# A change to a kernel

A Trainium2 kernel in Tile for eight cores. Each change is traced through the code before it is run; then its result is given, and at the end why.

## The inputs

From the reference program:

~~~python
D_MODEL = 1024
BATCH = 1
SEQ = 1024
DEPTH = 1
HEAD_DIM = 64
N_Q_HEADS = 8
N_KV_HEADS = 2
Q_PER_KV = N_Q_HEADS // N_KV_HEADS
ATTN_WIDTH = N_Q_HEADS * HEAD_DIM
KV_WIDTH = N_KV_HEADS * HEAD_DIM
WINDOW = 128
BLOCK = 128
N_BUCKETS = 32
MAX_DISTANCE = 128
SSM_HEAD_DIM = 64
SSM_HEADS = 8
SSM_GROUPS = 2
HEADS_PER_GROUP = SSM_HEADS // SSM_GROUPS
SSM_WIDTH = SSM_HEADS * SSM_HEAD_DIM
D_STATE = 128
CONV_K = 4
CHUNK = 128
XBC_WIDTH = SSM_WIDTH + 2 * SSM_GROUPS * D_STATE
MIX_WIDTH = ATTN_WIDTH + SSM_WIDTH
IN_WIDTH = ATTN_WIDTH + 2 * KV_WIDTH + SSM_WIDTH + XBC_WIDTH + SSM_HEADS
D_FF = -(-8 * D_MODEL // (3 * 256)) * 256
EPS = 1e-6
kernel_name = "hymba_swa_sink_ssd_adaln_block"
_first_inputs = setup_float32
_narrow_inputs = setup_float32
~~~

The reference program's inputs, by name, type and shape, before any split over the cores:

~~~text
x: bfloat16 [1, 1024, 1024]
c: bfloat16 [1, 1024]
ada_w: bfloat16 [1, 1024, 6144]
ada_b: bfloat16 [1, 6144]
norm1: bfloat16 [1, 1024]
w_in: bfloat16 [1, 1024, 2312]
conv_w: bfloat16 [1, 4, 1024]
conv_b: bfloat16 [1, 1024]
dt_bias: bfloat16 [1, 8]
A_log: bfloat16 [1, 8]
D_skip: bfloat16 [1, 8]
sinks: bfloat16 [1, 8]
attn_out_norm: bfloat16 [1, 512]
ssm_out_norm: bfloat16 [1, 512]
w_o: bfloat16 [1, 1024, 1024]
norm2: bfloat16 [1, 1024]
w_gate_up: bfloat16 [1, 1024, 5632]
w_down: bfloat16 [1, 2816, 1024]
rel_bias: bfloat16 [32, 8]
final_norm: bfloat16 [1024]
~~~

## The kernel

This version passes the check below. Parts that the changes do not touch are left out, as marked.

~~~python
from contextlib import ExitStack
import ml_dtypes
import numpy as np
from concourse import bass, mybir
from concourse.libnrt import (
    TRN2_NUM_CORES_PER_NODE as NODE,
    PhysicalAddress,
    get_dma_mask_from_physical,
    logical_to_physical_core_id,
)
I32 = mybir.dt.int32
BF, F16, F32 = mybir.dt.bfloat16, mybir.dt.float16, mybir.dt.float32
F = mybir.ActivationFunctionType
A = mybir.AluOpType
AX = mybir.AxisListType.X
EPS = 1e-6
NEG = -1.0e30
ALL8 = ("core_a", "core_b", "hbm")
def input_shard_spec():
    return {
        "c": (None, ALL8),
        "ada_w": (None, ALL8, None),
# ... lines 23 to 31 left out
def _bucket(dist):
    n = np.maximum(dist, 0)
    large = 16 + (np.log(np.maximum(n, 1) / 16) / np.log(128 / 16) * 16).astype(np.int32)
    return np.where(n < 16, n, np.minimum(large, 31)).astype(np.int32)
# ... lines 36 to 50 left out
    flags = np.zeros((8, 128, 16), np.float32)
# ... lines 52 to 60 left out
        flags[r] = row
# ... lines 62 to 65 left out
def _phys(lg, n4):
    return logical_to_physical_core_id(lg, n4, trn_type="TRN2")
# ... lines 68 to 73 left out
        def route(rank, base=base, n4=n4, me=me):
            to = _phys(base + rank, n4)
            pa = PhysicalAddress.from_phys(to)
            return dict(pid=pa.pnc, routing_id=pa.rid, dma_engine_mask=get_dma_mask_from_physical(me, to))
        def incoming(rank, base=base, n4=n4, me=me):
            return bin(get_dma_mask_from_physical(_phys(base + rank, n4), me)).count("1")
        yield r, route, incoming
def kernel(tc, ins, outs):
    nc = tc.nc
    V, S, G, T = nc.vector, nc.scalar, nc.gpsimd, nc.tensor
# ... lines 84 to 89 left out
    ins = {k: v[:] for k, v in ins.items()}
    EXPLN, TANH = "natural_log_exp_and_others", "exp_and_others"
    ET = mybir.EngineType
    es = ExitStack()
    with es:
        cp = es.enter_context(tc.sbuf_pool(name="cp", bufs=1))
        wk = es.enter_context(tc.sbuf_pool(name="wk", bufs=2))
        pp = es.enter_context(tc.psum_pool(name="pp", bufs=8))
        dp = es.enter_context(tc.tile_pool(name="dp", bufs=1, space=bass.MemoryType.DRAM))
        def ps(shape, dt=F32, name="ps"):
            return pp.tile(shape, dt, name=name, tag="b")
        def ct(shape, dt, name, tag=None):
            return cp.tile(shape, dt, name=name, tag=tag or name)
        def after(a, *bs):
            for b in bs:
                tc.add_manual_dep(
                    a.ins,
                    b.ins.name,
                    mybir.DependencyInfo(mybir.DependencyClass.Sync, mybir.DependencyReason.DATA),
                    reason="order",
                )
# ... lines 111 to 140 left out
        nc.scalar.dma_start(out=relb[0:32, :], in_=ins["rel_bias"])
        def ld(dst, src, depth=2, gate=None):
            d = nc.sync.dma_start(out=dst, in_=src)
            if len(queue) >= depth:
                after(d, queue[-depth])
            if gate is not None:
                after(d, gate)
            queue.append(d)
# ... lines 149 to 166 left out
        cbx = ins["conv_b"][0, bass.ds(gpar * 256, 256)].rearrange("(u f) -> u f", u=2)
        cbb = ins["conv_b"][0].rearrange("(s f) -> s f", f=256)[2:4, bass.ds(gpar * 128, 128)]
        G.dma_start(out=prB[16:18, :], in_=cbx)
        G.dma_start(out=prB[18:20, :], in_=cbb)
# ... lines 171 to 173 left out
        slow = mats[:, 384:512]
        kz = ct([128, 2, 384], F16, "kz")
        V.memset(kz[:], 0.0)
        eps = ct([128, 1], F32, "eps")
        V.memset(eps[:], EPS)
        ones1 = ct([1, 128], BF, "ones1")
        V.memset(ones1[:], 1.0)
        ones16 = ct([128, 256], F16, "ones16")
        V.memset(ones16[:], 1.0)
        nhalf = ct([128, 4], F32, "nhalf")
        G.memset(nhalf[:], -0.5)
        onesf = ct([128, 128], F32, "onesf")
        V.memset(onesf[:], 1.0)
        def rstd(dst, ms):
            n = ms.shape[-1]
            l = wk.tile([128, 4], F32, name="lnr")
            S.activation(l[:, 0:n], ms, F.Ln, bias=eps[:])
            S.activation(dst, l[:, 0:n], F.Exp, scale=-0.5)
        def rsq(dst, ms):
            G.tensor_tensor(dst, ms, nhalf[:, 0 : ms.shape[-1]], A.pow)
        def sum_eps(dst, src, wgt, scale=1.0):
            j_ = wk.tile([128, 256], BF, name="sj")
            V.tensor_tensor_reduce(j_[:, 0 : src.shape[-1]], src, wgt, scale, EPS, A.mult, A.add, dst)
        ce = ct([128, 1], F32, "ce")
        cond = ct([128, 1], F16, "cond")
        S.activation(ce[:], c_in[:], F.Exp, scale=-1.0)
        hrow = ct([1, 16], BF, "hrow")
        hnames = ("dt_bias", "A_log", "D_skip", "sinks")
        for n in range(2):
            nc.scalar.dma_start(out=hrow[:, 4 * n : 4 * n + 4], in_=ins[hnames[n]])
        V.tensor_scalar(ce[:], ce[:], 1.0, None, A.add)
        V.reciprocal(ce[:], ce[:])
        V.tensor_tensor(cond[:], ce[:], c_in[:], A.mult)
        kzf = kz[:].rearrange("p e f -> p (e f)")
        def warm(*ns):
            p_ = ps([128, 512], name="warm")
            for n in ns:
                T.matmul(p_[:, 0:n], kzf[:, 0:128], kzf[:, 0:n], start=True, stop=True)
        warm(512, 512, 512)
        pm = ps([128, 16], name="pm")
        for j in range(16):
            T.matmul(pm[:, j : j + 1], ada[:, j * 128 : j * 128 + 128], cond[:], start=True, stop=True)
        pf = ps([4, 384], name="pf")
        T.matmul(pf[:], relb[:], oh[:], start=True, stop=True)
        warm(512, 512, 512, 512)
        prC = ct([12, 128], BF, "prC")
# ... lines 220 to 225 left out
        fdr = dp.tile([4, 384], BF, name="fdr")
        sq = ct([128, 1024], BF, "sq")
        sqv = ct([128, 1024], BF, "sqv", "diag")
        ss = ct([128, 4], F32, "ss")
        rs = ct([128, 3], F32, "rs")
        def square_v(dst, src, acc):
            V.tensor_tensor_reduce(dst, src, src, 1.0 / 1024, 0.0, A.mult, A.add, acc)
        square_v(sqv[:], xt[:, 2, :], ss[:, 2:3])
        V.tensor_copy(fb[:], pf[:])
        G.dma_start(out=fdr[:], in_=fb[:])
        id16 = ct([128, 128], F16, "id16")
        G.tensor_copy(id16[:], ident)
        bias = ct([128, 4, 256], BF, "bias")
        fd = fdr[:]
        win_ap = bass.AP(tensor=fd.tensor, offset=fd.offset + 1, ap=[[1, 128], [384, 4], [1, 256]])
        win = ins["w_in"][0].rearrange("(k p) c -> p k c", p=128)
        wx = ct([128, 8, 512], BF, "wx")
        wq = ct([128, 8, 384], BF, "wq")
        wv = ct([128, 8, 64], BF, "wv")
        wz = ct([128, 8, 260], BF, "wz")
        ld(wx[:, :, 0:256], win[:, :, bass.ds(par * 256 + 1280, 256)], 8, gate=m1_ready)
        flags = ct([128, 16], F32, "flags")
        nc.sync.dma_start(out=flags[:], in_=flags_d[bass.ds(pid, 1), :, :].rearrange("o p f -> (o p) f"))
        ld(wz[:, :, 256:260], win[:, :, bass.ds(par * 4 + 2304, 4)], 8)
        ld(wx[:, :, 256:384], win[:, :, bass.ds(par * 128 + 1792, 128)], 8)
        for n in range(2, 4):
            nc.sync.dma_start(out=hrow[:, 4 * n : 4 * n + 4], in_=ins[hnames[n]])
        ld(mats[:, 128:512], mats_d[:, 128:512], 4)
        ld(wq[:, :, 0:256], win[:, :, bass.ds(par * 256, 256)], 4)
        ld(wq[:, :, 256:320], win[:, :, bass.ds(par * 64 + 512, 64)], 4)
        ld(bias[:], win_ap, 4)
        ld(wx[:, :, 384:512], win[:, :, bass.ds(par * 128 + 2048, 128)], 3)
        ld(ada[:, 2048:4096], ins["ada_w"][0, :, 2048:4096], 3)
        ld(ada[:, 4096:6144], ins["ada_w"][0, :, 4096:6144], 3)
        ld(wv[:], win[:, :, bass.ds(par * 64 + 640, 64)], 3)
        blk = ct([8, 2, 512], BF, "blk")
        wo = ct([128, 4, 1024], BF, "wo")
        wov = ins["w_o"][0]
        def load_mid(gate):
            ld(wz[:, :, 0:256], win[:, :, bass.ds(par * 256 + 768, 256)], 3, gate=gate)
            nc.sync.dma_start(out=prC[0:2, :], in_=row(ins["attn_out_norm"], 2))
            nc.sync.dma_start(out=prC[2:4, :], in_=row(ins["ssm_out_norm"], 2))
            nc.sync.dma_start(out=prC[4:12, :], in_=row(ins["norm2"], 8))
            nc.sync.dma_start(out=blk[:].rearrange("p h f -> p (h f)"), in_=blk_d[:, :])
            for f, o in ((2, 512), (3, 640), (0, 0), (1, 128)):
                ld(wo[:, f, :], wov[bass.ds(par * 256 + o, 128), :], 4)
        wgu_in = ins["w_gate_up"][0].rearrange("(k p) c -> p k c", p=128)
        wg = ct([128, 8, 1408], BF, "wg")
        wu = ct([128, 8, 1408], BF, "wu")
        wd = ct([128, 11, 1024], BF, "wd")
        wdv = ins["w_down"][0].rearrange("(t p) d -> p t d", p=128)
        fnb = ct([128, 1024], BF, "fnb")
        fn_ap = ins["final_norm"]
        late_loads = []
        for o, n in ((0, 256), (256, 256), (512, 448), (960, 448)):
            late_loads.append((wg[:, :, o : o + n], wgu_in[:, :, bass.ds(par * 1408 + o, n)]))
            late_loads.append((wu[:, :, o : o + n], wgu_in[:, :, bass.ds(par * 1408 + 2816 + o, n)]))
        for f in range(0, 11, 3):
            n = min(3, 11 - f)
            late_loads.append((wd[:, f : f + n, :], wdv[:, f : f + n, :]))
        late_loads.append((fnb[:], bass.AP(tensor=fn_ap.tensor, offset=fn_ap.offset, ap=[[0, 128], [1, 1024]])))
        late_loads.reverse()
        def load_more(n, gate=None, depth=2):
            for _ in range(min(n, len(late_loads))):
                dst, src = late_loads.pop()
                ld(dst, src, depth, gate=gate)
                gate = None
        ptp = ps([128, 56], BF, "ptp")
        T.transpose(ptp[:], prA[:], mats[0:56, 0:56])
        ptb = ps([128, 20], BF, "ptb")
        T.transpose(ptb[:], prB[:], mats[0:20, 0:20])
        warm(512, 512, 256)
        S.activation(sq[:], xt[:, 1, :], F.Square, scale=1.0 / 32, accum_out=ss[:, 1:2])
        S.activation(sq[:], xt[:, 0, :], F.Square, scale=1.0 / 32, accum_out=ss[:, 0:1])
        pc = ct([128, 56], F32, "pc")
        V.tensor_copy(pc[:], ptp[:])
        pcb = ct([128, 20], F32, "pcb")
        V.tensor_copy(pcb[:], ptb[:])
        diag = ct([128, 20, 128], BF, "diag")
        def taps(u, e=V):
            for k in range(5):
                c_ = 16 + u if k == 4 else 2 * k + u if u < 2 else 6 + 2 * k + u
                e.tensor_scalar(diag[:, 4 * k + u, :], ident, pcb[:, c_ : c_ + 1], 0.5, A.mult, A.mult)
        mod = ct([128, 48], F32, "mod")
        a1 = ct([128, 8], F32, "a1")
        V.tensor_reduce(mod[:, 0:16], ag1[:].rearrange("p r j -> p j r"), AX, A.add)
        V.tensor_tensor(mod[:, 0:16], mod[:, 0:16], pc[:, 0:16], A.add)
        rstd(rs[:], ss[:, 0:3])
        dgx = ct([128, 3, 128], F16, "dgx")
        for t in (1, 2):
            V.tensor_scalar(dgx[:, t, :], ident, rs[:, t : t + 1], None, A.mult)
        S.activation(dgx[:, 0, :], ident, F.Copy, scale=rs[:, 0:1])
        V.scalar_tensor_tensor(a1[:], mod[:, 8:16], 1.0, pc[:, 48:56], A.add, A.mult)
        triuf = ct([128, 128], F32, "triuf")
        taps(0, G)
        taps(1, G)
        G.tensor_copy(triuf[:], triu)
        taps(2, G)
        hT = ct([128, 8, 384], F16, "hT")
        pxt = []
        for k in range(8):
            p_ = ps([128, 384], name="pxt")
            for t in (1, 2, 0):
                o = t * 128
                T.matmul(p_[:, o : o + 128], xt[:, t, k * 128 : k * 128 + 128], dgx[:, t, :], start=True, stop=True)
            pxt.append(p_)
        for k in range(8):
            if k % 2 == 0:
                V.tensor_scalar(hT[:, k, :], pxt[k][:], a1[:, k : k + 1], mod[:, k : k + 1], A.mult, A.add)
            else:
                S.activation(hT[:, k, :], pxt[k][:], F.Identity, bias=mod[:, k : k + 1], scale=a1[:, k : k + 1])
        def b2(ap):
            return ap.unsqueeze(1).to_broadcast([128, 2, 4])
        def jr(ap):
            return ap.rearrange("p (j r) -> p j r", r=4)
        def b64(ap, n=4):
            return ap.unsqueeze(2).to_broadcast([128, n, 64])
        def hv(ap):
            return ap.rearrange("p (r d) -> p r d", d=64)
        qT = ct([128, 2, 256], F16, "qT")
        at = [{}, {}]
        pk = {}
        def kproj_mm(k0, k1):
            if k0 == 0:
                pk[0] = ps([128, 384], name="pk")
            for k in range(k0, k1):
                T.matmul(pk[0][:], wq[:, k, 256:384], hT[:, k, :], start=k == 0, stop=k == 7)
        def kproj_out():
            S.activation(kz[0:64, 0, :], pk[0][0:64, :], F.Copy)
            S.activation(kz[64:128, 1, :], pk[0][64:128, :], F.Copy)
        def qproj(j):
            pq = [ps([128, 128], name="pq") for _ in range(2)]
            at[j]["pq"] = pq
            for u in range(2):
                for k in range(8):
                    T.matmul(
                        pq[u][:],
                        wq[:, k, u * 128 : u * 128 + 128],
                        hT[:, k, 128 + j * 128 : 256 + j * 128],
                        start=k == 0,
                        stop=k == 7,
                    )
        def qproj_out(j):
            pq = at[j]["pq"]
            for u in range(2):
                S.activation(qT[:, u, j * 128 : j * 128 + 128], pq[u][:], F.Copy, scale=0.125)
        bias0 = ct([128, 4, 256], BF, "bias0")
        sb = ct([128, 4, 256], F32, "sb")
        xbT = ct([128, 4, 264], F16, "xbT")
        px = {}
        def x_mm(u, k):
            T.matmul(px[u][:], wx[:, k, u * 128 : u * 128 + 128], hT[:, k, 125:384], start=k == 0, stop=k == 7)
        def x_out(u, e=V):
            if e is S:
                S.activation(xbT[:, u, 0:3], px[u][:, 0:3], F.Copy, scale=flags[:, 1:2])
                S.activation(xbT[:, u, 3:259], px[u][:, 3:259], F.Copy)
            else:
                V.tensor_scalar(xbT[:, u, 0:3], px[u][:, 0:3], flags[:, 1:2], None, A.mult)
                V.tensor_copy(xbT[:, u, 3:259], px[u][:, 3:259])
        ya = ct([128, 2, 256], F16, "ya")
        ssA = ct([128, 2], F32, "ssA")
        def scores(j):
            a = at[j]
            a["nm"] = wk.tile([128, 4], F32, name="nm")
            a["esk"] = wk.tile([128, 4], F32, name="esk")
            a["rsum"] = wk.tile([128, 4], F32, name="rsum")
            a["s"] = []
            for u in range(2):
                p_ = ps([128, 2, 256], name="pscore")
                a["s"].append(p_)
                for e in range(2):
                    h = 2 * u + e
                    T.matmul(
                        p_[:, e, :],
                        qT[:, u, j * 128 : j * 128 + 128],
                        kz[:, e, j * 128 : j * 128 + 256],
                        start=True,
                        stop=True,
                    )
        def rowmax_u(j, u):
            a = at[j]
            for e in range(2):
                h = 2 * u + e
                b_ = (bias0, bias)[j][:, h, ::-1]
                V.tensor_tensor_reduce(
                    sb[:, h, :], a["s"][u][:, e, :], b_, -1.0, nsnk[:, h : h + 1], A.add, A.min, a["nm"][:, h : h + 1]
                )
        def rowmax_fin(j, u):
            a = at[j]
            h = slice(2 * u, 2 * u + 2)
            V.tensor_tensor(a["esk"][:, h], snk[:, h], a["nm"][:, h], A.add)
        def probs_u(j, u):
            rowmax_u(j, u)
            rowmax_fin(j, u)
            probs(j, 2 * u, 2 * u + 2)
        def probs(j, h0=0, h1=4):
            a = at[j]
            if h0 == 0:
                a["P"] = wk.tile([128, 4, 256], F16, name="Pm", tag="a")
            for h in range(h0, h1):
                S.activation(
                    a["P"][:, h, :],
                    sb[:, h, :],
                    F.Exp,
                    scale=-1.0,
                    bias=a["nm"][:, h : h + 1],
                    accum_out=a["rsum"][:, h : h + 1],
# ... lines 433 to 435 left out
        def ptrans(j):
            a = at[j]
            ppt = ps([128, 4, 128], F16, "ppt")
            ppt2 = ps([128, 4, 128], F16, "ppt")
            for h in range(4):
                for s_ in range(2):
                    T.transpose(
                        (ppt, ppt2)[h // 2][:, 2 * (h % 2) + s_, :], a["P"][:, h, s_ * 128 : s_ * 128 + 128], id16[:]
                    )
            a["ppt"] = ppt, ppt2
        def ptcopy(j):
            a = at[j]
            a["PT"] = wk.tile([128, 8, 128], F16, name="PT", tag="b")
            V.tensor_copy(a["PT"][:, 0:4, :], a["ppt"][0][:])
            S.activation(a["PT"][:, 4:8, :], a["ppt"][1][:], F.Copy)
            V.tensor_tensor(a["rsum"][:], a["rsum"][:], a["esk"][:], A.add)
            V.reciprocal(a["rsum"][:], a["rsum"][:])
        def pvalue(j):
            a = at[j]
            po = ps([128, 4, 64], name="po")
            for h in range(4):
                for s_ in range(2):
                    T.matmul(po[:, h, :], a["PT"][:, 2 * h + s_, :], vt[:, j + s_, :], start=s_ == 0, stop=s_ == 1)
            V.tensor_tensor(hv(ya[:, j, :]), po[:], b64(a["rsum"][:]), A.mult)
            sj = wk.tile([128, 256], BF, name="sj")
            at[j]["ss_ready"] = S.activation(sj[:], ya[:, j, :], F.Square, scale=512 ** -0.5, accum_out=ssA[:, j : j + 1])
            s_ = sem()
            n_ = cc.remote_dma_broadcast_einops(agA[:, j, :], ssA[:, j : j + 1], remote_sem=s_, repeat="R p f -> S p (R f)")
            cc.wait_inc(s_, n_, acquire=[agA[:, j, :]])
        ltd = ct([128, 2, 2, 4, 128], BF, "ltd")
        def decay_ops(j, n0, n1):
            for n in range(n0, n1):
                for hl, r in ((n // 4, n % 4),):
                    d = (dtA, dlo)[hl]
                    sc = d[:, 4 * j + r : 4 * j + r + 1]
                    if j:
                        S.activation(ltd[:, j, hl, r, :], triu, F.Copy, scale=sc)
                    else:
                        G.tensor_scalar(ltd[:, j, hl, r, :], triu, sc, None, A.mult)
        xcT = ct([128, 4, 256], BF, "xcT")
        cv = {}
        def conv_mm(u):
            pcv = ps([128, 256], name="pcv")
            cv[u] = pcv
            T.matmul(pcv[:], diag[:, 16 + u, :], ones16[:], start=True, stop=False)
            for k in (3, 2, 1, 0):
                T.matmul(pcv[:], diag[:, 4 * k + u, :], xbT[:, u, k : k + 256], start=False, stop=k == 0)
        def conv_act(u):
            th = wk.tile([128, 256], F32, name="th", tag="c")
            S.activation(th[:], cv[u][:], F.Tanh)
            V.scalar_tensor_tensor(xcT[:, u, :], th[:], 1.0, cv[u][:], A.add, A.mult)
        def mod2_send():
            pm2 = ps([128, 32], name="pm2")
            for j in range(32):
                T.matmul(pm2[:, j : j + 1], ada[:, 2048 + j * 128 : 2176 + j * 128], cond[:], start=True, stop=True)
            m2 = ct([128, 32], F32, "m2")
            at[0]["m2"] = S.activation(m2[:], pm2[:], F.Copy)
            s_ = sem()
            n2 = cc.remote_dma_broadcast_einops(ag2[:], m2[:], remote_sem=s_, repeat="R p f -> S p R f")
            cc.wait_inc(s_, n2, acquire=[ag2[:]])
        g16 = ct([128, 32], F16, "g16")
        red = ct([128, 2, 32], F32, "red")
        def mod2_recv():
            V.tensor_reduce(red[:, 0, :], ag2[:].rearrange("p r j -> p j r"), AX, A.add)
            G.tensor_tensor(mod[:, 16:48], red[:, 0, :], pc[:, 16:48], A.add)
            G.tensor_copy(g16[:, 0:8], mod[:, 16:24])
        def mod2_rest():
            G.tensor_copy(g16[:, 24:32], mod[:, 24:32])
            G.tensor_scalar(red[:, 1, 0:8], mod[:, 32:40], 1.0, None, A.add)
            G.tensor_tensor(g16[:, 16:24], red[:, 1, 0:8], pcn[:, 4:12], A.mult)
            G.tensor_scalar(g16[:, 8:16], mod[:, 40:48], 0.5, None, A.mult)
        sh8 = ct([8, 128], F16, "sh8")
        def shift_rows():
            pg = ps([8, 128], F16, name="psh")
            T.transpose(pg[:], g16[:, 24:32], id16[:])
            S.activation(sh8[:], pg[:], F.Copy)
        def spread_h(n, hf, dst, later=False):
            pg = ps([128, 512], name="pg")
            for j in range(4):
                c_ = n * 8 + hf * 4 + j
                T.matmul(
                    pg[:, j * 128 : j * 128 + 128],
                    g16[:, c_ : c_ + 1].to_broadcast([128, 128]),
                    id16[:],
                    start=True,
                    stop=True,
                )
            def copy():
                S.activation(dst[:, hf * 512 : hf * 512 + 512], pg[:], F.Copy)
            if later:
                return copy
            copy()
        mid2 = ct([128, 7, 256], BF, "mid2")
        xdt, xdec, Br = mid2[:, 0:2], mid2[:, 2:5], mid2[:, 5].rearrange("p (j f) -> p j f", j=2)
        xr = ct([128, 2, 256], BF, "xr")
        flat2 = lambda ap: ap.rearrange("p j f -> p (j f)")
        zs = ct([128, 2, 256], F32, "zs")
        def zproj(j, pz=None):
            if pz is None:
                pz = ps([128, 256], name="pz")
            for k in range(8):
                T.matmul(pz[:, 0:256], hT[:, k, 128 + j * 128 : 256 + j * 128], wz[:, k, 0:256], start=k == 0, stop=k == 7)
            return pz
        def zsilu(j, src):
            zsilu_s(j, src)
            zsilu_v(j, src)
        def zsilu_s(j, src):
            at[j]["zth"] = wk.tile([128, 256], F16, name="zth")
            S.activation(at[j]["zth"][:], src, F.Tanh, scale=0.5)
        def zsilu_v(j, src):
            th = at[j]["zth"]
            V.scalar_tensor_tensor(zs[:, j, :], th[:], 1.0, src, A.add, A.mult)
        mid = ct([128, 3, 1024], BF, "mid", "wx")
        W = mid[:, 0].rearrange("p (j r f) -> p j r f", j=2, r=4)
        mst = mid[:, 1:3].rearrange("p j f -> p (j f)")[:, 0:1536].rearrange("p (j q f) -> p j q f", j=2, q=3)
        def ssd_mats_mm(j):
            pb = ps([128, 4, 128], name="pb")
            for hl in range(2):
                T.matmul(
                    pb[:].rearrange("p r f -> p (r f)"),
                    slow,
                    ltd[:, j, hl].rearrange("p r f -> p (r f)"),
                    start=hl == 0,
                    stop=hl == 1,
                )
            return pb
        def ssd_mats_exp(j, pb):
            L = wk.tile([128, 4, 128], BF, name="L", tag="b")
            S.activation(L[:], pb[:], F.Exp)
            at[j]["L"] = L
        def ssd_mats(j):
            ssd_mats_exp(j, ssd_mats_mm(j))
        def ssd_cb(j):
            cs = slice(j * 128, j * 128 + 128)
            pcb_ = ps([128, 128], name="pcb")
            T.matmul(pcb_[:], xcT[:, 2, cs], xcT[:, 3, cs], start=True, stop=True)
            at[j]["cb"] = pcb_
        def ssd_w(j):
            cbm = wk.tile([128, 128], BF, name="cbm")
            V.tensor_tensor(cbm[:], at[j]["cb"][:], triu, A.mult)
            V.tensor_tensor(W[:, j], at[j]["L"][:], cbm[:].unsqueeze(1).to_broadcast([128, 4, 128]), A.mult)
        def ssd_y(j):
            py = ps([128, 256], name="py")
            for r in range(4):
                o = slice(r * 64, r * 64 + 64)
                T.matmul(py[:, o], W[:, j, r, :], xdt[:, j, o], start=True, stop=False)
                T.matmul(py[:, o], dI[:, r, :], xr[:, j, o], start=False, stop=True)
            at[j]["py"] = py
        wts = ct([128, 2, 3, 4], F32, "wts")
        De = ct([128, 3, 4], F32, "De")
        agDq = agD[:].rearrange("p (q g) f -> p q g f", g=2)
        fl4 = lambda c_: flags[:, c_ : c_ + 3].unsqueeze(2).to_broadcast([128, 3, 4])
        def carry_weights():
            G.tensor_tensor(De[:], agDq[:, 0:3, bass.ds(gpar, 1), :].rearrange("p q g f -> p q (g f)"), fl4(2), A.mult)
            G.tensor_tensor(De[:], De[:], fl4(5), A.add)
            G.tensor_copy(wts[:, 0], fl4(2))
            G.tensor_tensor(wts[:, 0, 1, :], wts[:, 0, 1, :], De[:, 2, :], A.mult)
            G.tensor_tensor(De[:, 1, :], De[:, 1, :], De[:, 2, :], A.mult)
            G.tensor_tensor(wts[:, 0, 0, :], wts[:, 0, 0, :], De[:, 1, :], A.mult)
            G.tensor_tensor(wts[:, 1], wts[:, 0], cd[:, 0, :].unsqueeze(1).to_broadcast([128, 3, 4]), A.mult)
        yT = ct([128, 2, 4, 128], BF, "yT")
        agTq = agT[:].rearrange("p (q g) f -> p q g f", g=2)
        def carry(j):
            m_ = mst[:, j].rearrange("p q (r d) -> p q r d", d=64)
            src = agTq[:, 0:3, bass.ds(vpar, 1), :].rearrange("p q g (r d) -> p q (g r) d", d=64)
            V.tensor_tensor(m_, src, wts[:, j].unsqueeze(3).to_broadcast([128, 3, 4, 64]), A.mult)
        def state_out(j):
            cs = slice(j * 128, j * 128 + 128)
            pyo = ps([128, 256], name="pyo")
            at[j]["pyo"] = pyo
            if j:
                T.matmul(pyo[:], xcT[:, 3, cs], S0[:], start=True, stop=False)
            for q in range(3):
                T.matmul(pyo[:], xcT[:, 3, cs], mst[:, j, q, :], start=(q == 0 and j == 0), stop=q == 2)
        def mix_gate(j, between=None):
            pyo = at[j]["pyo"]
            yg = wk.tile([128, 256], F32, name="yg", tag="c")
            at[j]["yg"] = yg
            V.tensor_tensor(hv(yg[:]), hv(pyo[:]), b64(ecd[:, 4 * j : 4 * j + 4]), A.mult)
            V.tensor_tensor(yg[:], at[j]["py"][:], yg[:], A.add)
            if between is not None:
                between()
            V.tensor_tensor(yg[:], yg[:], zs[:, j, :], A.mult)
        def attn_stat(j):
            ra = wk.tile([128, 1], F32, name="ra")
            at[j]["ra"] = ra
            sum_eps(ra[:], agA[:, j, :], flags[:, 8:16])
            rsq(ra[:], ra[:])
        def attn_dg(j):
            ra = at[j]["ra"]
            dg = wk.tile([128, 128], F16, name="dg")
            V.tensor_scalar(dg[:], id16[:], ra[:], None, A.mult)
            at[j]["dg"] = dg
        def mix_norm(j, between=None):
            yg = at[j]["yg"]
            rr = wk.tile([128, 1], F32, name="rr")
            sum_eps(rr[:], yg[:], yg[:], 1.0 / 1024)
            rsq(rr[:], rr[:])
            if between is not None:
                between()
            yn = wk.tile([128, 256], F16, name="yns")
            V.tensor_scalar(yn[:], yg[:], rr[:], None, A.mult)
            at[j]["yn"] = yn
        def mix_stat(j):
            yg = at[j]["yg"]
            rab = wk.tile([128, 2], F32, name="rab")
            at[j]["rab"] = rab
            sum_eps(rab[:, 1:2], yg[:], yg[:], 1.0 / 1024)
            sum_eps(rab[:, 0:1], agA[:, j, :], flags[:, 8:16])
            rsq(rab[:], rab[:])
        def mix_apply(j):
            yg, rab = at[j]["yg"], at[j]["rab"]
            yn = wk.tile([128, 256], F16, name="yns")
            V.tensor_scalar(yn[:], yg[:], rab[:, 1:2], None, A.mult)
            at[j]["yn"] = yn
            dg = wk.tile([128, 128], F16, name="dg")
            V.tensor_scalar(dg[:], id16[:], rab[:, 0:1], None, A.mult)
            at[j]["dg"] = dg
        def mix_alloc(j):
            at[j]["pt"] = ps([128, 2, 128], F16, "pty"), ps([128, 2, 128], name="pty")
        def mix_t(j):
            yn, dg = at[j]["yn"], at[j]["dg"]
            pt, pt2 = at[j]["pt"]
            for u in range(2):
                T.transpose(pt[:, u, :], yn[:, u * 128 : u * 128 + 128], id16[:])
            for u in range(2):
                T.matmul(pt2[:, u, :], ya[:, j, u * 128 : u * 128 + 128], dg[:], start=True, stop=True)
            for u in range(2):
                V.tensor_scalar(yT[:, j, 2 + u, :], pt[:, u, :], pcn[:, 2 + u : 3 + u], None, A.mult)
            for u in range(2):
                S.activation(yT[:, j, u, :], pt2[:, u, :], F.Copy, scale=pcn[:, u : u + 1])
        tx_ready = {}
        PARTS = [[(0, 512), (512, 768), (768, 1024)], [(0, 512), (512, 1024)]]
        def w_out_part(j, n):
            lo, hi = PARTS[j][n]
            p_ = ps([128, 512], name="pw")
            v = p_[:, 0 : hi - lo]
            for f in (2, 3, 0, 1):
                T.matmul(v, yT[:, j, f, :], wo[:, f, lo:hi], start=f == 2, stop=f == 1)
            tx_ready[j, n] = V.tensor_tensor(tx[j][:, lo:hi], v, gb[:, 0, lo:hi], A.mult)
            return p_
        def swap(dst, src, cuts):
            ss_ = [sem() for _ in cuts]
            for r, route, incoming in _arms(tc, [ET.Pool]):
                to = route(r ^ 1)
                for s_, (a, b) in zip(ss_, cuts):
                    cc.remote_dma(dst[:, a:b], src[:, a:b], remote_sem=s_, **to)
            for s_, (a, b) in zip(ss_, cuts):
                cc.wait_inc(s_, 16, acquire=[dst[:, a:b]], expected_ns=2000)
# ... lines 685 to 688 left out
        HALVES = [(0, 512), (512, 1024)]
        CUTS = [(0, 512), (512, 832), (832, 1024)]
        def add_own(dst, a, b, lo, hi, e=V):
            e.tensor_tensor(dst[:, lo:hi], a[:, lo:hi], b[:, lo:hi], A.add)
        def shift_start(j):
            fin[j]["pt"] = []
            for hf in range(2):
                pt = ps([128, 4, 128], name="pth")
                if j == 0:
                    T.matmul(pt[:].rearrange("p k f -> p (k f)"), sh8[:], blk[:, hf, :], start=True, stop=False)
                fin[j]["pt"].append(pt)
        hs = [slice(0, 512), slice(512, 1024)]
        def ffn_in(j):
            s2 = wk.tile([128, 3], F32, name="s2")
            x1a = wk.tile([128, 1024], BF, name="x1a", tag="a")
            fin[j]["x1a"] = x1a
            r1 = wk.tile([128, 1], F32, name="r1f")
# ... lines 706 to 717 left out
        def ffn_dg(j):
            dg = wk.tile([128, 128], F16, name="dg")
            V.tensor_scalar(dg[:], id16[:], fin[j]["r1"][:], None, A.mult)
            fin[j]["dg"] = dg
        def ffn_in2(j):
            dg, x1a = fin[j]["dg"], fin[j]["x1a"]
            rows = slice(j * 128, j * 128 + 128)
            for hf in range(2):
                pt = fin[j]["pt"][hf]
                for k_ in range(4):
                    c_ = slice((hf * 4 + k_) * 128, (hf * 4 + k_) * 128 + 128)
                    T.matmul(pt[:, k_, :], x1a[:, c_], dg[:], start=j == 1, stop=j == 1 or k_ == 3)
                if j and not hf:
                    sh = mod[:, 24:28].unsqueeze(2).to_broadcast([128, 4, 128])
                    V.tensor_tensor(h2T[:, 0:4, rows], pt[:], sh, A.add)
                elif j:
                    for k_ in range(4):
                        S.activation(h2T[:, 4 + k_, rows], pt[:, k_, :], F.Identity, bias=mod[:, 28 + k_ : 29 + k_])
                elif hf:
                    V.tensor_copy(h2T[:, 4:8, rows], pt[:])
                else:
                    S.activation(h2T[:, 0:4, rows], pt[:], F.Copy)
        up = {}
        def up_mm(j, i0):
            rows = slice(j * 128, j * 128 + 128)
            pgu = ps([128, 2, 2, 128], name="pgu")
            up[j, i0] = pgu
            for i in range(min(2, 11 - i0)):
                for w_, wt in ((0, wg), (1, wu)):
                    for k in range(8):
                        T.matmul(
                            pgu[:, w_, i, :],
                            wt[:, k, (i0 + i) * 128 : (i0 + i) * 128 + 128],
                            h2T[:, k, rows],
                            start=k == 0,
                            stop=k == 7,
                        )
        def up_act(j, i0):
            rows = slice(j * 128, j * 128 + 128)
            n = min(2, 11 - i0)
            pgu = up[j, i0]
            sg = wk.tile([128, 2, 128], F32, name="sg", tag="c")
            S.activation(sg[:, 0:n, :], pgu[:, 0, 0:n, :], F.Tanh, scale=0.5)
            V.scalar_tensor_tensor(sg[:, 0:n, :], sg[:, 0:n, :], 1.0, pgu[:, 0, 0:n, :], A.add, A.mult)
            V.tensor_tensor(actT[:, i0 : i0 + n, rows], sg[:, 0:n, :], pgu[:, 1, 0:n, :], A.mult)
        def ffn_up(j, i0):
            up_mm(j, i0)
            up_act(j, i0)
        def ffn_down(j, a, b):
            p_ = ps([128, 512], name="pd")
            for f in range(11):
                T.matmul(p_[:, 0 : b - a], actT[:, f, j * 128 : j * 128 + 128], wd[:, f, a:b], start=f == 0, stop=f == 10)
            V.tensor_tensor(td[:, j, a:b], p_[:, 0 : b - a], gb[:, 1, a:b], A.mult)
        def down0_mm(f0, f1):
            for f in range(f0, f1):
                for hf in range(2):
                    T.matmul(down0[hf][:], actT[:, f, 0:128], wd[:, f, hs[hf]], start=f == 0, stop=f == 10)
        def down0_out():
            for hf in range(2):
                V.tensor_tensor(td[:, 0, hs[hf]], down0[hf][:], gb[:, 1, hs[hf]], A.mult)
        def final_start(j, cuts):
            fin[j]["s2"] = wk.tile([128, 4], F32, name="s2")
            fin[j]["xf"] = wk.tile([128, 1024], BF, name="xf", tag="a")
        def final_sum(j, cuts, n):
            a, b = cuts[n]
            V.tensor_tensor(x1[:, j, a:b], x1[:, j, a:b], rx2[:, j, a:b], A.add)
            acc = fin[j]["s2"][:, n : n + 1]
            if b - a < 256:
                square_v(sq[:, a:b], x1[:, j, a:b], acc)
            else:
                S.activation(sq[:, a:b], x1[:, j, a:b], F.Square, scale=1.0 / 32, accum_out=acc)
        def final_scale(j, cuts, n):
            a, b = cuts[n]
            V.tensor_tensor(fin[j]["xf"][:, a:b], x1[:, j, a:b], fnb[:, a:b], A.mult)
        def final(j, cuts, between=None):
            n = len(cuts)
            r1 = wk.tile([128, 1], F32, name="r1f")
            sum_eps(r1[:], fin[j]["s2"][:, 0:n], onesf[:, 0:n])
            if between is not None:
                between()
            rsq(r1[:], r1[:])
            for n_, o in enumerate((vpar * 512, 512 - vpar * 512)):
                V.tensor_scalar(yo[:, j, n_, :], fin[j]["xf"][:, bass.ds(o, 512)], r1[:], None, A.mult)
# ... lines 801 to 816 left out
            px[u] = ps([128, 259], name="px")
        def dt_mm(k):
            for j in range(2):
                T.matmul(
                    pdt[:, 4 * j : 4 * j + 4],
                    hT[:, k, 128 + j * 128 : 256 + j * 128],
                    wz[:, k, 256:260],
                    start=k == 0 and j == 0,
                    stop=k == 7 and j == 1,
                )
        phb = ps([128, 16], name="phb")
        hb = ct([128, 16], F32, "hb")
        steps = [dt_mm, lambda k: x_mm(0, k), lambda k: x_mm(1, k)]
        for s_ in range(8):
            for a, step in enumerate(steps):
# ... lines 832 to 834 left out
            if s_ == 5:
                T.matmul(phb[:], ones1[:], hrow[:], start=True, stop=True)
        V.tensor_copy(hb[:], phb[:])
        dtb, alg, dsk, snk = (hb[:, 4 * n : 4 * n + 4] for n in range(4))
        nsnk = ct([128, 4], F32, "nsnk")
        ea = ct([128, 4], F32, "ea")
        S.activation(ea[:], alg, F.Exp)
        px[2] = ps([128, 259], name="px")
        for k in range(8):
            x_mm(2, k)
        dtr = ct([128, 8], F32, "dtr")
        V.tensor_tensor(jr(dtr[:]), jr(pdt[:]), b2(dtb), A.add)
        ax = ct([128, 8], F32, "ax")
        V.scalar_tensor_tensor(ax[:], dtr[:], -1.0, dtr[:], A.mult, A.max)
        S.activation(ax[:], ax[:], F.Exp, scale=-1.0)
        x_out(0)
        S.activation(ax[:], ax[:], F.Ln, bias=1.0)
        S.preload_act_table_set(TANH)
        x_out(1)
        dt_ = ct([128, 8], F32, "dt_")
        V.scalar_tensor_tensor(dt_[:], dtr[:], 0.0, ax[:], A.max, A.add)
        dtA = ct([128, 8], F32, "dtA")
        V.scalar_tensor_tensor(jr(dtA[:]), jr(dt_[:]), -1.0, b2(ea[:]), A.mult, A.mult)
        conv_mm(0)
        pa = ps([128, 16], name="pa")
        T.matmul(pa[:, 0:8], triuf[:], dtA[:], start=True, stop=True)
        T.matmul(pa[:, 8:16], onesf[:], dtA[:], start=True, stop=True)
        x_out(2)
        acs = ct([128, 16], F32, "acs")
        V.tensor_copy(acs[:], pa[:])
        dec = ct([128, 12], F32, "dec")
        V.tensor_tensor(dec[:, 4:12], acs[:, 8:16], acs[:, 0:8], A.subtract)
        V.tensor_tensor(dec[:, 0:4], dec[:, 4:8], acs[:, 12:16], A.add)
        conv_mm(1)
        ecd = ct([128, 16], F32, "ecd")
        S.activation(ecd[:], acs[:], F.Exp)
        cd = jr(ecd[:, 8:16])
        conv_act(0)
        Dp = ct([128, 4], F32, "Dp")
        V.tensor_tensor(Dp[:], cd[:, 0, :], cd[:, 1, :], A.mult)
# ... lines 875 to 877 left out
        S.activation(dec[:], dec[:], F.Exp)
        V.tensor_copy(wq[:, :, 320:384], wq[:, :, 256:320])
        conv_mm(2)
        conv_act(1)
        dtd = ct([128, 12], F32, "dtd")
        V.tensor_tensor(dtd[:, 0:4], dec[:, 0:4], dt_[:, 0:4], A.mult)
        V.tensor_tensor(dtd[:, 4:8], dec[:, 8:12], dt_[:, 4:8], A.mult)
        conv_act(2)
        dI = ct([128, 4, 128], BF, "dI")
        for r in range(4):
            S.activation(dI[:, r, :], ident, F.Copy, scale=dsk[:, r : r + 1])
        dbf = ct([128, 8], BF, "dbf")
        dlo = ct([128, 8], F32, "dlo")
# ... lines 891 to 895 left out
        for u in range(2):
            for j in range(2):
                T.transpose(ptx[:, j, u * 128 : u * 128 + 128], xcT[:, u, j * 128 : j * 128 + 128], ident)
        px_v = hv(ptx[:].rearrange("p j f -> p (j f)"))
        V.tensor_tensor(hv(flat2(xdec[:, 0:2, :])), px_v, b64(dtd[:, 0:8], 8), A.mult)
        V.tensor_tensor(hv(flat2(xdt)), px_v, b64(dt_[:], 8), A.mult)
        kproj_mm(0, 4)
        ptB = ps([128, 2, 128], BF, "ptB")
        for j in range(2):
            T.transpose(ptB[:, j, :], xcT[:, 2, j * 128 : j * 128 + 128], ident)
        S.activation(Br, ptB[:], F.Copy)
        kproj_mm(4, 8)
        pT = ps([128, 256], name="pT")
        for j in range(2):
# ... lines 910 to 914 left out
        cc.wait_inc(s_, nT, acquire=[agT[:]])
        decay_ops(0, 4, 8)
        carry_weights()
        kproj_out()
        qproj(0)
        qproj_out(0)
        S.activation(xr[:], ptx[:], F.Copy)
        decay_ops(1, 0, 2)
        V.tensor_scalar(nsnk[:], snk, -1.0, None, A.mult)
        V.tensor_scalar(bias0[:, :, 128:256], bias[:, :, 128:256], flags[:, 0:1], None, A.add)
        load_mid(Tm_ready)
        load_more(1, None, 4)
        scores(0)
        taps(3)
        probs_u(0, 0)
        probs_u(0, 1)
        px[3] = ps([128, 259], name="px")
        for k in range(8):
            x_mm(3, k)
        x_out(3)
        mid = ct([128, 3, 1024], BF, "mid", "wx")
        W = mid[:, 0].rearrange("p (j r f) -> p j r f", j=2, r=4)
        mst = mid[:, 1:3].rearrange("p j f -> p (j f)")[:, 0:1536].rearrange("p (j q f) -> p j q f", j=2, q=3)
        carry(0)
        pb = ssd_mats_mm(0)
        vt = ct([128, 3, 64], F16, "vt")
        pv = ps([128, 3, 64], name="pv")
        for t in range(3):
            for k in range(8):
                T.matmul(pv[:, t, :], hT[:, k, t * 128 : t * 128 + 128], wv[:, k, :], start=k == 0, stop=k == 7)
        conv_mm(3)
        conv_act(3)
        ssd_mats_exp(0, pb)
        S.activation(vt[:], pv[:], F.Copy)
        ptrans(0)
        ptcopy(0)
        zproj_out = zproj(0)
        ssd_cb(0)
        ssd_w(0)
        zsilu_s(0, zproj_out[:])
        decay_ops(1, 2, 5)
        pvalue(0)
        state_out(0)
        ssd_y(0)
        mix_gate(0, lambda: zsilu_v(0, zproj_out[:]))
        mod2_send()
        decay_ops(1, 5, 8)
        pn = ps([128, 12], BF, "pn")
        T.transpose(pn[:], prC[:], mats[0:12, 0:12])
        pcn = ct([128, 12], F32, "pcn")
        load_more(3, at[0]["m2"])
        qproj(1)
        qproj_out(1)
        pz1 = zproj(1)
        late = ct([128, 6, 1024], BF, "late", "ada")
        td, yo = late[:, 0:2], late[:, 2:4].rearrange("p j (h f) -> p j h f", h=2)
        a2b = late[:, 4].bitcast(F16)
        tx = {0: late[:, 5], 1: late[:, 3]}
        gb = ct([128, 2, 1024], F16, "gb", "diag")
        mix_stat(0)
        mod2_recv()
        V.tensor_copy(pcn[:], pn[:])
        V.tensor_scalar(pcn[:, 2:4], pcn[:, 2:4], 0.5, None, A.mult)
        V.tensor_tensor(dtd[:, 8:12], dec[:, 4:8], dt_[:, 0:4], A.mult)
        mod2_rest()
        zsilu_s(1, pz1[:])
        mix_apply(0)
        zsilu_v(1, pz1[:])
        mix_alloc(0)
        mix_t(0)
        V.tensor_tensor(hv(xdec[:, 2, :]), hv(xr[:, 0, :]), b64(dtd[:, 8:12]), A.mult)
        carry(1)
        spread_h(0, 0, gb[:, 0])
        spread_h(0, 1, gb[:, 0])
        w_out_part(0, 0)
        shift_rows()
        spread_h(2, 0, a2b)
        w_out_part(0, 1)
        w_out_part(0, 2)
        spread_h(2, 1, a2b)
        swap(rx[:, 0], tx[0], PARTS[0])
        load_more(99, tx_ready[0, 1])
        add_own(xs[0], xt[:, 1], tx[0], *PARTS[0][2], G)
        for lo, hi in PARTS[0][0:2]:
            add_own(xs[0], xt[:, 1], tx[0], lo, hi)
        h2T = ct([128, 8, 256], F16, "h2T", "wq")
        actT = ct([128, 11, 256], BF, "actT", "hT")
        ffn_in(0)
        ssd_mats(1)
        scores(1)
        shift_start(0)
        ffn_dg(0)
        rowmax_u(1, 0)
        pS = ps([128, 256], name="pS")
        T.matmul(pS[:], Br[:, 0, :], xdec[:, 2, :], start=True, stop=True)
        S0 = ct([128, 256], BF, "S0")
        S.activation(S0[:], pS[:], F.Copy)
        ssd_cb(1)
        spread_h(1, 0, gb[:, 1])
        gb1_copy = spread_h(1, 1, gb[:, 1], True)
        ffn_in2(0)
        state_out(1)
        gb1_copy()
        rowmax_fin(1, 0)
        rowmax_u(1, 1)
        rowmax_fin(1, 1)
        probs(1)
        up_mm(0, 0)
        ssd_w(1)
        up_act(0, 0)
        up_mm(0, 2)
        ssd_y(1)
        ptrans(1)
        mix_gate(1)
        up_act(0, 2)
        ptcopy(1)
        up_mm(0, 4)
        pvalue(1)
        mix_norm(1)
        up_act(0, 4)
        up_mm(0, 6)
        up_act(0, 6)
        attn_stat(1)
        attn_dg(1)
        up_mm(0, 8)
        mix_alloc(1)
        mix_t(1)
        up_act(0, 8)
        up_mm(0, 10)
        for n in range(2):
            w_out_part(1, n)
        up_act(0, 10)
        swap(rx[:, 1], tx[1], PARTS[1])
# ... lines 1048 to 1088 left out
~~~

## The check

Each version is built for the chip and then run in the instruction-level simulator with its race detector on. The run must end, and the outputs must be finite and agree with the reference within bounds. A version can fail by a data race, a semaphore race, a deadlock, NaN or inf, wrong values, a read of memory that it has not written, or a refusal by the build. The simulator fills memory that was never written with NaN and refuses most reads of bytes that still belong to an earlier tile. Tile gives a tile its slot at its first write; tiles of one tag take their slots in the order in which the code first writes them, while other ready work may be reordered; a deadlock over slots is found when the kernel is built.

## Change 1, to the kernel above

~~~diff
--- before.py
+++ after.py
@@ -272,7 +272,6 @@
         wgu_in = ins["w_gate_up"][0].rearrange("(k p) c -> p k c", p=128)
         wg = ct([128, 8, 1408], BF, "wg")
         wu = ct([128, 8, 1408], BF, "wu")
-        wd = ct([128, 11, 1024], BF, "wd")
         wdv = ins["w_down"][0].rearrange("(t p) d -> p t d", p=128)
         fnb = ct([128, 1024], BF, "fnb")
         fn_ap = ins["final_norm"]
@@ -280,10 +279,6 @@
         for o, n in ((0, 256), (256, 256), (512, 448), (960, 448)):
             late_loads.append((wg[:, :, o : o + n], wgu_in[:, :, bass.ds(par * 1408 + o, n)]))
             late_loads.append((wu[:, :, o : o + n], wgu_in[:, :, bass.ds(par * 1408 + 2816 + o, n)]))
-        for f in range(0, 11, 3):
-            n = min(3, 11 - f)
-            late_loads.append((wd[:, f : f + n, :], wdv[:, f : f + n, :]))
-        late_loads.append((fnb[:], bass.AP(tensor=fn_ap.tensor, offset=fn_ap.offset, ap=[[0, 128], [1, 1024]])))
         late_loads.reverse()
         def load_more(n, gate=None, depth=2):
             for _ in range(min(n, len(late_loads))):
@@ -345,14 +340,14 @@
         qT = ct([128, 2, 256], F16, "qT")
         at = [{}, {}]
         pk = {}
-        def kproj_mm(k0, k1):
+        def kproj_mm(k0, k1, a=0, b=256):
             if k0 == 0:
-                pk[0] = ps([128, 384], name="pk")
+                pk[a] = ps([128, 256], name="pk")[:, 0 : b - a]
             for k in range(k0, k1):
-                T.matmul(pk[0][:], wq[:, k, 256:384], hT[:, k, :], start=k == 0, stop=k == 7)
-        def kproj_out():
-            S.activation(kz[0:64, 0, :], pk[0][0:64, :], F.Copy)
-            S.activation(kz[64:128, 1, :], pk[0][64:128, :], F.Copy)
+                T.matmul(pk[a], wq[:, k, 256:384], hT[:, k, a:b], start=k == 0, stop=k == 7)
+        def kproj_out(a=0, b=256):
+            S.activation(kz[0:64, 0, a:b], pk[a][0:64, :], F.Copy)
+            S.activation(kz[64:128, 1, a:b], pk[a][64:128, :], F.Copy)
         def qproj(j):
             pq = [ps([128, 128], name="pq") for _ in range(2)]
             at[j]["pq"] = pq
@@ -373,15 +368,13 @@
         sb = ct([128, 4, 256], F32, "sb")
         xbT = ct([128, 4, 264], F16, "xbT")
         px = {}
-        def x_mm(u, k):
-            T.matmul(px[u][:], wx[:, k, u * 128 : u * 128 + 128], hT[:, k, 125:384], start=k == 0, stop=k == 7)
-        def x_out(u, e=V):
-            if e is S:
-                S.activation(xbT[:, u, 0:3], px[u][:, 0:3], F.Copy, scale=flags[:, 1:2])
-                S.activation(xbT[:, u, 3:259], px[u][:, 3:259], F.Copy)
-            else:
+        def x_mm(u, k, a=0, b=259):
+            T.matmul(px[u][:, a:b], wx[:, k, u * 128 : u * 128 + 128], hT[:, k, 125 + a : 125 + b], start=k == 0, stop=k == 7)
+        def x_out(u, a=0, b=259):
+            if a == 0:
                 V.tensor_scalar(xbT[:, u, 0:3], px[u][:, 0:3], flags[:, 1:2], None, A.mult)
-                V.tensor_copy(xbT[:, u, 3:259], px[u][:, 3:259])
+                a = 3
+            V.tensor_copy(xbT[:, u, a:b], px[u][:, a:b])
         ya = ct([128, 2, 256], F16, "ya")
         ssA = ct([128, 2], F32, "ssA")
         def scores(j):
@@ -474,16 +467,16 @@
                         G.tensor_scalar(ltd[:, j, hl, r, :], triu, sc, None, A.mult)
         xcT = ct([128, 4, 256], BF, "xcT")
         cv = {}
-        def conv_mm(u):
-            pcv = ps([128, 256], name="pcv")
+        def conv_mm(u, a=0, b=256):
+            pcv = ps([128, 256], name="pcv")[:, 0 : b - a]
             cv[u] = pcv
-            T.matmul(pcv[:], diag[:, 16 + u, :], ones16[:], start=True, stop=False)
+            T.matmul(pcv, diag[:, 16 + u, :], ones16[:, a:b], start=True, stop=False)
             for k in (3, 2, 1, 0):
-                T.matmul(pcv[:], diag[:, 4 * k + u, :], xbT[:, u, k : k + 256], start=False, stop=k == 0)
-        def conv_act(u):
+                T.matmul(pcv, diag[:, 4 * k + u, :], xbT[:, u, a + k : b + k], start=False, stop=k == 0)
+        def conv_act(u, a=0, b=256):
             th = wk.tile([128, 256], F32, name="th", tag="c")
-            S.activation(th[:], cv[u][:], F.Tanh)
-            V.scalar_tensor_tensor(xcT[:, u, :], th[:], 1.0, cv[u][:], A.add, A.mult)
+            S.activation(th[:, a:b], cv[u], F.Tanh)
+            V.scalar_tensor_tensor(xcT[:, u, a:b], th[:, a:b], 1.0, cv[u], A.add, A.mult)
         def mod2_send():
             pm2 = ps([128, 32], name="pm2")
             for j in range(32):
@@ -545,7 +538,7 @@
         def zsilu_v(j, src):
             th = at[j]["zth"]
             V.scalar_tensor_tensor(zs[:, j, :], th[:], 1.0, src, A.add, A.mult)
-        mid = ct([128, 3, 1024], BF, "mid", "wx")
+        mid = ct([128, 3, 1024], BF, "mid", "wd")
         W = mid[:, 0].rearrange("p (j r f) -> p j r f", j=2, r=4)
         mst = mid[:, 1:3].rearrange("p j f -> p (j f)")[:, 0:1536].rearrange("p (j q f) -> p j q f", j=2, q=3)
         def ssd_mats_mm(j):
@@ -930,22 +923,25 @@
         probs_u(0, 1)
         px[3] = ps([128, 259], name="px")
         for k in range(8):
-            x_mm(3, k)
-        x_out(3)
-        mid = ct([128, 3, 1024], BF, "mid", "wx")
+            x_mm(3, k, 0, 131)
+        x_out(3, 0, 131)
+        mid = ct([128, 3, 1024], BF, "mid", "wd")
         W = mid[:, 0].rearrange("p (j r f) -> p j r f", j=2, r=4)
         mst = mid[:, 1:3].rearrange("p j f -> p (j f)")[:, 0:1536].rearrange("p (j q f) -> p j q f", j=2, q=3)
         carry(0)
         pb = ssd_mats_mm(0)
         vt = ct([128, 3, 64], F16, "vt")
-        pv = ps([128, 3, 64], name="pv")
-        for t in range(3):
-            for k in range(8):
-                T.matmul(pv[:, t, :], hT[:, k, t * 128 : t * 128 + 128], wv[:, k, :], start=k == 0, stop=k == 7)
-        conv_mm(3)
-        conv_act(3)
+        def vproj(t0, t1):
+            pv = ps([128, 3, 64], name="pv")[:, t0:t1, :]
+            for t in range(t0, t1):
+                for k in range(8):
+                    T.matmul(pv[:, t - t0, :], hT[:, k, t * 128 : t * 128 + 128], wv[:, k, :], start=k == 0, stop=k == 7)
+            return pv
+        pv = vproj(0, 2)
+        conv_mm(3, 0, 128)
+        conv_act(3, 0, 128)
         ssd_mats_exp(0, pb)
-        S.activation(vt[:], pv[:], F.Copy)
+        S.activation(vt[:, 0:2, :], pv, F.Copy)
         ptrans(0)
         ptcopy(0)
         zproj_out = zproj(0)
@@ -965,7 +961,13 @@
         load_more(3, at[0]["m2"])
         qproj(1)
         qproj_out(1)
-        pz1 = zproj(1)
+        kproj_mm(0, 8, 256, 384)
+        kproj_out(256, 384)
+        px[3] = ps([128, 259], name="px")
+        for k in range(8):
+            x_mm(3, k, 131, 259)
+        pv = vproj(2, 3)
+        S.activation(vt[:, 2:3, :], pv, F.Copy)
         late = ct([128, 6, 1024], BF, "late", "ada")
         td, yo = late[:, 0:2], late[:, 2:4].rearrange("p j (h f) -> p j h f", h=2)
         a2b = late[:, 4].bitcast(F16)
@@ -977,9 +979,8 @@
         V.tensor_scalar(pcn[:, 2:4], pcn[:, 2:4], 0.5, None, A.mult)
         V.tensor_tensor(dtd[:, 8:12], dec[:, 4:8], dt_[:, 0:4], A.mult)
         mod2_rest()
-        zsilu_s(1, pz1[:])
+        x_out(3, 131, 259)
         mix_apply(0)
-        zsilu_v(1, pz1[:])
         mix_alloc(0)
         mix_t(0)
         V.tensor_tensor(hv(xdec[:, 2, :]), hv(xr[:, 0, :]), b64(dtd[:, 8:12]), A.mult)
@@ -987,10 +988,10 @@
         spread_h(0, 0, gb[:, 0])
         spread_h(0, 1, gb[:, 0])
         w_out_part(0, 0)
+        w_out_part(0, 1)
+        w_out_part(0, 2)
         shift_rows()
         spread_h(2, 0, a2b)
-        w_out_part(0, 1)
-        w_out_part(0, 2)
         spread_h(2, 1, a2b)
         swap(rx[:, 0], tx[0], PARTS[0])
         load_more(99, tx_ready[0, 1])
@@ -1005,16 +1006,20 @@
         shift_start(0)
         ffn_dg(0)
         rowmax_u(1, 0)
+        conv_mm(3, 128, 256)
         pS = ps([128, 256], name="pS")
         T.matmul(pS[:], Br[:, 0, :], xdec[:, 2, :], start=True, stop=True)
         S0 = ct([128, 256], BF, "S0")
         S.activation(S0[:], pS[:], F.Copy)
-        ssd_cb(1)
         spread_h(1, 0, gb[:, 1])
         gb1_copy = spread_h(1, 1, gb[:, 1], True)
+        pz1 = zproj(1)
         ffn_in2(0)
+        conv_act(3, 128, 256)
+        ssd_cb(1)
         state_out(1)
         gb1_copy()
+        zsilu(1, pz1[:])
         rowmax_fin(1, 0)
         rowmax_u(1, 1)
         rowmax_fin(1, 1)
@@ -1024,6 +1029,11 @@
         up_act(0, 0)
         up_mm(0, 2)
         ssd_y(1)
+        wd = ct([128, 11, 1024], BF, "wd")
+        for f in range(0, 11, 3):
+            n = min(3, 11 - f)
+            ld(wd[:, f : f + n, :], wdv[:, f : f + n, :])
+        ld(fnb[:], bass.AP(tensor=fn_ap.tensor, offset=fn_ap.offset, ap=[[0, 128], [1, 1024]]))
         ptrans(1)
         mix_gate(1)
         up_act(0, 2)
~~~

### Trace

1. Hunks in diff order.
 - `wd` allocation and its four load pieces, plus the `fnb` load, leave `late_loads`.
 - `kproj_mm`/`kproj_out` take a column range; `pk` is keyed by `a`; the PSUM tile is 256 wide and sliced.
 - `x_mm`/`x_out` take a range; the `e` argument goes.
 - `conv_mm`/`conv_act` take a range; `cv[u]` is now a sliced AP.
 - `mid` (twice) moves from tag "wx" to tag "wd".
 - `x_mm(3)`, `x_out(3)`, `conv(3)` and the V projection (`vproj`) are split in halves.
 - After `qproj(1)`: second half of K, of `px[3]` and of `vt`; `zproj(1)` leaves this place.
 - `x_out(3, 131, 259)` replaces `zsilu_s(1)`; `zsilu_v(1)` is removed.
 - `w_out_part(0, 1)` and `(0, 2)` move before `shift_rows`.
 - `conv_mm(3, 128, 256)` goes after `rowmax_u(1, 0)`; `zproj(1)`, `conv_act(3, 128, 256)`, `ssd_cb(1)` and `zsilu(1)` are placed around `ffn_in2(0)`.
 - `wd` and its loads, and `fnb`'s load, come after `ssd_y(1)`.

2. K projection. `kproj_mm(0, 4)` and `(4, 8)` use a=0, b=256: `pk[0]` is created at k0=0 and accumulates k=0..7 from `hT[:, k, 0:256]`. `kproj_out()` fills `kz` columns 0:256. `scores(0)` reads `kz[:, e, 0:256]`, all written. The later `kproj_mm(0, 8, 256, 384)` makes `pk[256]` 128 wide, and `kproj_out(256, 384)` fills 256:384. `scores(1)` reads 128:384 and comes later in the code. The copied weights `wq[:, :, 320:384]` precede both. Every column has a writer.

3. Channel block 3. `x_mm(3, k, 0, 131)` reads `hT` 125:256. `x_out(3, 0, 131)` writes `xbT` 0:3 and then, with a=3, 3:131. `conv_mm(3, 0, 128)` at tap k reads k:128+k, at most column 130. The second half writes `px[3]` 131:259 from `hT` 256:384 in a new tile, and only 131:259 is read. `conv_mm(3, 128, 256)` reads 128+k:256+k, at most 258. The last read equals the last written column. The two conv halves write `xcT[:, 3, 0:128]` and `[128:256]`. `ssd_cb(0)` and `state_out(0)` use the first; `ssd_cb(1)` and `state_out(1)` follow `conv_act(3, 128, 256)`.

4. V projection. `vproj(0, 2)` writes `pv[:, 0]` and `pv[:, 1]`. `vproj(2, 3)` slices 2:3 and writes index 2-2=0 of that slice, and `vt[:, 2:3, :]` receives the same shape. `pvalue(0)` reads `vt` 0 and 1; `pvalue(1)` reads 1 and 2. Groups in a bank run one after another, so the Trainium skill's PSUM page, where a `first_mm` clears the bits of the bank and not data, leaves finished sums intact.

5. Is `wx` still alive for `x_mm(3, k, 131, 259)`? Only `mid` took its slot before, and `mid` now has tag "wd". `wq` is taken by `h2T`, first written in `ffn_in2(0)`, after the late K projection. `hT` is taken by `actT`, first written in `up_act(0, 0)`, after `zproj(1)`. Code order is safe for these three.

6. Tag "wd": `mid` (6144 bytes), then `wd` (11*1024*2 = 22528). The old layout had 22528 plus a `wx` slot of 8192, and the new one has the same, so space does not grow. The last reads of `mid` are `mst[:, 1]` in `state_out(1)` and `W[:, 1]` in `ssd_y(1)`, both ahead of the loads in code. The loads wait for that release on SP. Nothing leading to `ssd_y(1)` is queued behind them in the printed lines. `wd` is bound before the printed part ends, and `down0_mm` and `ffn_down` are closures over it; their calls lie in left-out lines.

7. Tag "diag": `sqv`, `diag`, then `gb = ct([128, 2, 1024], F16, "gb", "diag")`, with one buffer. `gb` is first written by the copy in `spread_h(0, 0, gb[:, 0])`. The new `conv_mm(3, 128, 256)` reads `diag` and stands later in the code. The release of `diag` needs all its accessors, so the `gb` copy must wait for that conv. Does the conv in turn wait for `gb`?

8. Data first: the conv needs `xbT` (from `x_out(3, 131, 259)`), `diag` and `ones16`. None of them depends on `gb`. A remaining dependence is its PSUM tile, under tag "b" with 8 slots, first written in code order.

9. Tag "b" tiles from `spread_h(0, 0)` on: pg, pg, pw, pw, pw, psh, pg, pg, pb, pscore, pscore, pth, pth, then pcv. Earlier tiles (`pn`, `pq`, `pk[256]`, `px[3]`, `pv`, `pty`) have readers independent of `gb`.
 - Held until `gb` exists: the first two pg (copied into `gb`) and three pw (their readers multiply by `gb`): 5.
 - psh frees through `sh8`; the two later pg free through `a2b`, whose tag "ada" was last read by `mod2_send`.
 - pb frees through `ssd_mats_exp(1)`. The two pscore free through `rowmax_u(1, 0)` and `rowmax_u(1, 1)`, which need `bias`, `nsnk` and `sb`, not `gb`.
 - The two pth are held until `ffn_in2(0)`, whose chain through `tx` needs `gb`: 7 held.
 - pcv takes the eighth.

 So the conv can run, `diag` is released, and the `gb` copy follows. No cycle is closed by slots, with none to spare. It requires that ready work, `rowmax_u(1, 1)` included, is scheduled ahead of the parked `gb` copy.

10. Does `swap` break that? It stands between the `gb` writers and the conv, and its sends read `tx[0]`. `_arms` is partly left out. It is called with `[ET.Pool]` only, and a conditional's body is one scheduling unit that admits nothing inside. That does not by itself hold PE or Vector work behind it. If the unit closed off earlier scheduling for all engines, the cycle of step 7 would be real. `ffn_in` is also partly left out; one more PSUM tile held in it would take the eighth slot.

11. After pcv: pS frees through `S0`, one pg through `gb[:, 1]`, one pg waits for `gb1_copy`, pz1 for `zsilu(1)`. Once `gb` is written, the five tiles of step 9 free. pcb and pyo wait for `ssd_w(1)` and `mix_gate(1)`, and `zs[:, 1]` is written before `mix_gate(1)`. No knot here.

12. Semaphores: no send or wait is added or removed. New operands are legal: matmul outputs lie in fp32 PSUM inside one bank (259*4 = 1036 bytes), and PSUM is read by Scalar and Vector only. `load_more(99)` now pops four pairs at most, and `wd`'s readers still wait for the loads.

13. Weighing: values, slices and slot lifetimes agree with the printed code. The riskiest access is the late read of `diag` by `conv_mm(3, 128, 256)` behind `gb`'s claim on the slot. It is met by the count of 5 + 2 + 1 = 8 in step 9 with reordering. The forecast is a pass, with a slot deadlock at build as the clear alternative.

Verdict before the run: it passes the check (chance of passing: 53 in 100).

### Result

The version deadlocked.

~~~text
concourse.bass_interp.DeadlockException: Deadlock detected!
Tile gb_781 (needed by I-820, InstActivation from kernel.py::517) is waiting for a slot of tag 'diag' of pool 'cp' (bufs=1); all of that tag's slots are held by diag_253.
Tile pb_2423 (needed by I-2424, InstMatmult from kernel.py::547) is waiting for a slot of tag 'b' of pool 'pp' (bufs=8); all of that tag's slots are held by pg_815, pg_821, pg_848, pg_854, psh_845, pw_827, pw_833, pw_839.
If the tiles on a line above must be live at the same time, raise bufs= for their tag or give some of them another tag.
Core 0, ins I-826, InstActivation from kernel.py::517 deadlocked waiting for instruction I-820, InstActivation from kernel.py::517 to start in instruction I-826
Core 0, ins I-832, InstTensorTensor from kernel.py::668 deadlocked waiting for instruction I-820, InstActivation from kernel.py::517 to complete in instruction I-832
Core 0, ins I-838, InstTensorTensor from kernel.py::668 deadlocked waiting for instruction I-826, InstActivation from kernel.py::517 to complete in instruction I-838
Core 0, ins I-838, InstTensorTensor from kernel.py::668 deadlocked waiting for instruction I-832, InstTensorTensor from kernel.py::668 to start in instruction I-838
Core 0, ins I-844, InstTensorTensor from kernel.py::668 deadlocked waiting for instruction I-838, InstTensorTensor from kernel.py::668 to start in instruction I-844
Core 0, ins I-847, InstActivation from kernel.py::504 deadlocked waiting for instruction I-826, InstActivation from kernel.py::517 to start in instruction I-847
Core 0, ins I-853, InstActivation from kernel.py::517 deadlocked waiting for instruction I-847, InstActivation from kernel.py::504 to start in instruction I-853
Core 0, ins I-859, InstActivation from kernel.py::517 deadlocked waiting for instruction I-853, InstActivation from kernel.py::517 to start in instruction I-859
Core 0, ins I-860, BassTileSwitchBlock from kernel.py::69 deadlocked waiting f
~~~

## Trying a fix

`gb_781` wants tag 'diag', which `diag_253` holds until `conv_mm(3, 128, 256)`, the line the change put after `rowmax_u(1, 0)`, has read the taps. I-820 and I-826 copy `pg_815` and `pg_821` into `gb`; I-832, I-838 and I-844 read `gb` before freeing `pw_827`, `pw_833` and `pw_839`. I-847 waits for I-826 to start, I-853 for I-847, I-859 for I-853, so `psh_845`, `pg_848` and `pg_854` stay held too. That is 2 + 3 + 1 + 2 = 8 slots. `pb_2423` for I-2424 in `ssd_mats_mm(1)` gets none, and the convolution behind it never runs. The message is cut at I-860. One repair is to place the last read of `diag` ahead of the first write of `gb`. Its inputs are complete after `x_out(3, 131, 259)`; moving `conv_act` forward also frees its PSUM tile.

~~~diff
--- before.py
+++ after.py
@@ -981,4 +981,5 @@
         mod2_rest()
         x_out(3, 131, 259)
+        conv_mm(3, 128, 256)
         mix_apply(0)
         mix_alloc(0)
@@ -986,4 +987,5 @@
         V.tensor_tensor(hv(xdec[:, 2, :]), hv(xr[:, 0, :]), b64(dtd[:, 8:12]), A.mult)
         carry(1)
+        conv_act(3, 128, 256)
         spread_h(0, 0, gb[:, 0])
         spread_h(0, 1, gb[:, 0])
@@ -1007,5 +1009,4 @@
         ffn_dg(0)
         rowmax_u(1, 0)
-        conv_mm(3, 128, 256)
         pS = ps([128, 256], name="pS")
         T.matmul(pS[:], Br[:, 0, :], xdec[:, 2, :], start=True, stop=True)
@@ -1016,5 +1017,4 @@
         pz1 = zproj(1)
         ffn_in2(0)
-        conv_act(3, 128, 256)
         ssd_cb(1)
         state_out(1)
~~~

The convolution now needs only `xbT`, `diag` and `ones16`, and both its PSUM tile and `diag` are released before `spread_h(0, 0, gb[:, 0])`. The `gb` copies can then start and the eight tiles drain in order. `pcv` is live beside only the two `pty` tiles, and `th` still precedes every `sg` under tag "c". No space is added. The remaining risk is a second fault behind this one, likely around the late `wd` loads or the left-out end. Chance of passing: 77 in 100.

The patched version passed the check.

The run confirms that the patched version passes in the simulator; it was not run on a chip. It does not test the two moves separately, so moving `conv_act(3, 128, 256)` is not proven necessary. The patch cures the fault and keeps the split of channel block 3. It gives up the late place of that half's convolution, which now stands ahead of the `gb` copies and `swap`. The second fault feared in the forecast did not appear.

## Why change 1 failed

The check states one of the rules at work here: tiles of one tag are first written in code order. Tile frees a slot only after all accessors of its tile. So `pb`, both pscore and both pth had to get slots before the late convolution's own tile could. Before the change, the whole `conv_mm(3)` stood ahead of the first write of `gb`, which protected the shared tag.

On a chip. The build stops while the instructions are being ordered, so no program exists and nothing reaches a chip.

The trace in hindsight. Step 7 found the pair and asked the right question; step 9 closed it wrongly. It wrote "psh frees through `sh8`; the two later pg free through `a2b`" from data dependences alone, assuming that those Scalar copies would be ordered ahead of the parked `gb` copies. The check's remark that other ready work may be reordered was taken to hold for these Scalar copies; the message shows I-847 waiting for I-826 to start.

Without that assumption, step 9's own list fills the pool before `pb`, with `pb`, two pscore, two pth and then pcv still to come in tag "b". "pcv takes the eighth" fails with it, and so does the count 5 + 2 + 1 = 8 on which step 13 rests its forecast. The patched version needs no such count, because the last read of `diag` stands ahead of `gb`.

Step 10 asked whether the block in `swap` holds work back. The block I-860 is among the stuck entries, but how far it contributed is not shown.

To carry over. When a change moves a read of a tile past the first write of another tile that shares its single-buffer tag, count in code order the PSUM tiles up to the moved read's own tile, starting with those already held when that write is parked, its own source included. A slot whose reader needs the parked tile stays held. Where instructions on one engine wait for one another to start, as I-847 does for I-826 here, do not rely on a slot being freed by a reader that comes later in the code on the same engine as a parked instruction.
